# A change to a kernel

A Trainium2 kernel in raw Bass for eight cores. Each change is traced through the code before it is run; then its result is given, and at the end why.

## The inputs

From the reference program:

~~~python
D_MODEL = 1024
BATCH = 1
SEQ = 2048
DEPTH = 1
GRID_W = 64
CTX_LEN = 256
N_HEADS = 8
HEAD_DIM = 64
D_ATTN = N_HEADS * HEAD_DIM
D_HYENA = 512
HYENA_ORDER = 2
FILTER_HIDDEN = 64
POS_BANDS = 16
POS_FEATS = 1 + 2 * POS_BANDS
DECAY_TARGET = 1e-2
DECAY_FAST_PCT = 0.3
DECAY_SLOW_PCT = 1.5
D_FF = 2816
CONV_WIDTH = 3
WIN_ROWS = 8
WIN_COLS = 16
ROPE_BASE = 10000.0
RMS_EPS = 1e-6
N_BRANCHES = 2
N_MOD = 6
D_IN = 3 * D_ATTN + (HYENA_ORDER + 1) * D_HYENA + N_BRANCHES * D_MODEL
kernel_name = 'hybrid_na_hyena_convffn_dit_block'
~~~

The reference program's inputs, by name, type and shape, before any split over the cores:

~~~text
x: float32 [1, 2048, 1024]
c: float32 [1, 1024]
ctx: float32 [1, 256, 1024]
c_ctx: float32 [1024]
w_mod: float32 [1, 1024, 6144]
b_mod: float32 [1, 6144]
norm_mix_pre: float32 [1, 1024]
norm_mix_post: float32 [1, 1024]
norm_ffn_pre: float32 [1, 1024]
norm_ffn_post: float32 [1, 1024]
w_in: float32 [1, 1024, 5120]
b_in: float32 [1, 5120]
na_rpb: float32 [1, 8, 15, 31]
hy_conv_w: float32 [1, 3, 1536]
hy_conv_b: float32 [1, 1536]
hy_filt_w1: float32 [1, 33, 64]
hy_filt_b1: float32 [1, 64]
hy_filt_w2: float32 [1, 64, 64]
hy_filt_b2: float32 [1, 64]
hy_filt_w3: float32 [1, 64, 1024]
hy_filt_b3: float32 [1, 1024]
hy_sin_freq: float32 [1, 2, 64]
hy_decay: float32 [1, 2, 512]
hy_skip: float32 [1, 512]
w_o_na: float32 [1, 512, 1024]
w_o_hy: float32 [1, 512, 1024]
w_out: float32 [1, 1024, 1024]
ffn_w_up: float32 [1, 1024, 5632]
ffn_conv_w: float32 [1, 3, 5632]
ffn_conv_b: float32 [1, 5632]
ffn_w_down: float32 [1, 2816, 1024]
~~~

## The kernel

This version passes the check below. Parts that the changes do not touch are left out, as marked.

~~~python
from contextlib import ExitStack
import concourse.bass as bass
import numpy as np
from concourse import mybir
F32 = mybir.dt.float32
F32R = mybir.dt.float32r
ALU = mybir.AluOpType
ACT = mybir.ActivationFunctionType
AX = mybir.AxisListType
ds = bass.ds
P = 128
BANK = 512
CORES = 8
D_MODEL, SEQ, CTX = 1024, 2048, 256
KD = D_MODEL // P
# ... lines 16 to 18 left out
KH = D_HYENA // P
# ... lines 20 to 22 left out
RMS_EPS = 1e-6
MASKED = -1e30
OWN = SEQ // CORES
LOCAL = OWN + 2
# ... lines 27 to 37 left out
Q0, K0, V0, U0, X00, GATE0, IN_CHUNKS = 0, 4, 8, 12, 20, 24, 40
MOD_CHUNKS = 48
SH_MIX, SC_MIX, G_MIX, SH_FFN, SC_FFN, G_FFN = (KD * i for i in range(6))
BLK = OWN
NFFT = 2 * BLK
# ... lines 43 to 49 stand in the diff
_at = 0
for _name, _n in (("b_in", 40), ("b_mod", 48), ("mix_pre", 8), ("mix_post", 8), ("ffn_pre", 8), ("ffn_post", 8),
                  ("hy_w0", 12), ("hy_w1", 12), ("hy_w2", 12), ("hy_b", 12), ("skip", 4),
                  ("ff_w0", 44), ("ff_w1", 44), ("ff_w2", 44), ("ff_b", 44)):
    VEC[_name] = _at
    _at += _n
N_VEC = _at
EDGE, OWN_BLK, SIDE, SIGN = 0, 2, 2 + BLOCKS, 2 + 3 * BLOCKS
N_COREC = SIGN + 2
class Core:
# ... lines 60 to 66 stand in the diff
        return ctx.enter_context(nc.sbuf_tensor(f"{tag}_{name}", shape, dt))
    def ps(name, shape):
        return ctx.enter_context(nc.psum_tensor(f"{tag}_{name}", shape, F32))
    def sem(name):
        s = ctx.enter_context(nc.semaphore(f"{tag}_{name}"))
        sems.append(s)
        return s
    sb.tag = tag
# ... lines 75 to 88 left out
def setup_phase(nc, core):
    d = core.d
    with ExitStack() as ctx:
        sb, ps, sem, sems = scope(nc, ctx, "setup")
        const_in = sem("const_in")
        with nc.Block() as block:
            @block.sync
            def _(sp):
                sp.dma_start(core.vec[:, :], d["vec"]).then_inc(const_in, 16)
                sp.dma_start(core.corec[:, :], d["corec"]).then_inc(const_in, 16)
                sp.dma_start(core.mean[:, :], d["mean"]).then_inc(const_in, 16)
# ... lines 100 to 106 stand in the diff
    magic = float(1.5 * 2 ** 23)
    pi_below = 3.1415925
    N_T = SEQ // P
    CHAIN = 7
# ... lines 111 to 117 stand in the diff
        w3 = sb("w3", [P, 2 * D_HYENA])
        sines = sb("sines", [P, 2, half])
        hid = sb("hid", [P, 4])
        decay = sb("decay", [P, 2, D_HYENA])
        neg_t = sb("neg_t", [P, 2, N_T])
        drop = sb("drop", [P, 2, N_T])
# ... lines 124 to 126 left out
        wm = sb("wm", [P, WM, KD // 2, BANK])
        mod_row = sb("mod_row", [2, MOD1 * P])
        dec = sb("dec", [P, 4, D_HYENA])
        kc = sb("kc", [P, 2, 2, D_HYENA])
        kabs = sb("kabs", [P, KABS, D_HYENA])
# ... lines 132 to 140 stand in the diff
        ps_n = ps("ps_n", [P, BANK])
        x_in = [sem(f"x_in{h}") for h in range(2)]
        xl_in = [sem(f"xl_in{b}") for b in range(XL)]
        wm_in = [sem(f"wm_in{m}") for m in range(WM)]
        kc_stored = [sem(f"kc_stored{b}") for b in range(2)]
        x_sq, x_used, xl_sq, xl_used, ms_done, eps_added, rooted, rs_done = (
            sem(n) for n in ("x_sq", "x_used", "xl_sq", "xl_used", "ms_done", "eps_added", "rooted", "rs_done"))
        z_in, const_in, next_x = sem("z_in"), sem("const_in"), sem("next_x")
        ready, mm_layer, layer, wrap = (sem(n) for n in ("ready", "mm_layer", "layer", "wrap"))
        silu, wm_used, mod_mm, mod_out, mod_flip, mod_done = (sem(n) for n in ("silu", "wm_used", "mod_mm", "mod_out", "mod_flip", "mod_done"))
# ... lines 151 to 162 stand in the diff
        @block.sync
        def _(sp):
# ... lines 165 to 171 left out
            def load_mod(n):
                if n >= WM:
                    sp.wait_ge(wm_used, n - WM + 1)
# ... lines 175 to 193 left out
            sp.dma_start(core.ident[:, :], d["ident"]).then_inc(const_in, 16)
            for n in range(WM, 2 * GROUPS):
                load_mod(n)
            load_tokens(0)
            for k in range(KD):
                load_local(k)
# ... lines 200 to 207 stand in the diff
            sp.wait_ge(next_x, 16 * FIRST)
        @block.gpsimd
        def _(pool):
# ... lines 211 to 213 left out
            pool.memset(core.rs[:, :], 1.0).then_inc(ready, 1)
            pool.memset(ksum[:, :], 0.0).then_inc(ksum_done, 1)
            for n in range(2 * N_T):
                pool.wait_ge(kabs_done, n + 1)
                pool.wait_ge(ksum_done, n + 1)
                nc.gpsimd.tensor_tensor(ksum[:, :], ksum[:, :], kabs[:, n % KABS, :], ALU.add).then_inc(ksum_done, 1)
                k = SUMS.get(n - 1, 0)
# ... lines 221 to 227 stand in the diff
                if g >= 2:
                    pe.wait_ge(mod_out, g - 1)
                for h in range(2):
                    n = 2 * g + h
                    pe.wait_ge(wm_in[n % WM], 16 * (n // WM) + 16)
                    for k in range(KD // 2):
                        last = nc.tensor.matmul(ps_s[0:2, g % 2, :], core.cond[:, KD // 2 * h + k, :], wm[:, n % WM, k, :],
                                                start=(h == 0 and k == 0), stop=(h == 1 and k == KD // 2 - 1))
                    last.then_inc(wm_used, 1)
                pe.wait_ge(wm_used, 2 * g + 2)
                pe.sem_inc(mod_mm, 1)
# ... lines 239 to 244 left out
            def tile(n):
                t, s = divmod(n, 2)
                if t % (N_T // 2) == 0:
                    c = t // (N_T // 2)
                    if s == 0:
                        pe.wait_ge(layer, 3 + c)
                    else:
                        pe.wait_ge(moved[c], 16)
# ... lines 253 to 259 left out
            pe.wait_ge(silu, 1)
            for c in range(2):
# ... lines 262 to 269 stand in the diff
                    last = nc.tensor.matmul(ps_n[row:row + 32, 0:n], core.mean[:, 0:32], xl[:, k % XL, ds(lo, n)], start=(k == 0), stop=(k == KD - 1))
                last.then_inc(xl_used, 1)
            pe.wait_ge(layer, 4)
# ... lines 273 to 286 stand in the diff
                    for m in range(PER):
                        last = nc.tensor.matmul(mean_square[:, m:m + 1], xsum[:, ds(P * m, P)], core.mean[:, 0:1], start=True, stop=True)
                    last.then_inc(ms_done, 1)
            pe.wait_ge(ksum_done, 2 * N_T + 1)
            pe.wait_ge(eps_added, 2)
# ... lines 292 to 295 left out
        def _(act):
            def square(k):
                if k % (KD // 2) == 0:
                    act.wait_ge(x_in[k // (KD // 2)], 16)
# ... lines 300 to 308 stand in the diff
            def modulation(g):
                act.wait_ge(mod_mm, g + 1)
                nc.scalar.activation(mod_row[:, ds(BANK * g, BANK)], ps_s[0:2, g % 2, :], ACT.Copy).then_inc(mod_out, 1)
            act.wait_ge(z_in, 16 * N_Z)
            nc.scalar.activation(core.cond[:, :, :], cond[:, :, :], ACT.Silu).then_inc(silu, 1)
            def sine(n, c):
                act.wait_ge(wrap, CHAIN * (2 * n + c + 1))
                at = ds(quarter * c, quarter)
                if n == 0:
                    nc.scalar.activation(h1[:, at], turns[:, at], ACT.Sin).then_inc(layer, 1)
                    return
                nc.scalar.activation(h1[64:, at], turns[64:, at], ACT.Sin).then_inc(turned, 1)
                nc.scalar.activation(sines[0:64, 0, at], turns[0:64, at], ACT.Sin).then_inc(layer, 1)
                act.wait_ge(turned, c + 1)
                act.dma_start(sines[0:64, 1, at], h1[64:, at]).then_inc(moved[c], 16)
            sine(0, 0)
            modulation(0)
            sine(0, 1)
            modulation(1)
            act.wait_ge(const_in, 16 * N_CONST)
# ... lines 329 to 335 stand in the diff
                if n >= 4:
                    act.wait_ge(kc_done, n - 3)
                nc.scalar.activation(dec[:, n % 4, :], decay[:, s, :], ACT.Exp, bias=drop[:, s, t:t + 1], scale=neg_t[:, s, t:t + 1]).then_inc(dec_done, 1)
            def magnitudes(n):
                act.wait_ge(kc_done, n + 1)
                if n >= KABS:
                    act.wait_ge(ksum_done, n - KABS + 2)
                nc.scalar.activation(kabs[:, n % KABS, :], kc[:, n // 2 % 2, n % 2, :], ACT.Abs).then_inc(kabs_done, 1)
            def store(t):
                if t < 2:
                    for s in range(2):
                        act.wait_ge(kc_done, 2 * t + s + 1)
                        act.dma_start(d["kc"][BLOCKS * (1 - s), t], kc[:, t % 2, s, :]).then_inc(kc_stored[t % 2], 16)
# ... lines 349 to 353 left out
            for n in range(2 * N_T + LAG):
                if n < 2 * N_T:
                    decays(n)
                if n >= 5 and n % 2 == 1:
# ... lines 358 to 373 stand in the diff
            act.wait_ge(next_stored, 16)
        @block.vector
        def _(dve):
            done = [0]
            def chain(ins):
# ... lines 379 to 385 stand in the diff
                    at = ds(quarter * c, quarter)
                    y, w = h2[:, at], turns[:, at]
                    dve.wait_ge(mm_layer, 2 * n + c + 1)
                    if n:
                        dve.wait_ge(layer, c + 1)
# ... lines 391 to 397 left out
            for t in range(N_T):
                r, b = t // 2, t % 2
                for s in range(2):
                    n = 2 * t + s
                    if n == FLIP_AT + 2:
                        dve.wait_ge(mod_flip, 1)
# ... lines 404 to 409 stand in the diff
                    if t in (2, 3):
# ... lines 411 to 420 left out
                dve.wait_ge(part, t if t > 2 else 2)
# ... lines 422 to 438 stand in the diff
    d, vec, u, x_group = core.d, core.vec, core.u, core.x_group
# ... lines 440 to 459 stand in the diff
        block_ctx = ExitStack()
        block = block_ctx.enter_context(nc.Block())
        jobs = [(g, c) for g in range(GROUPS) for c in range(CHUNKS)]
# ... lines 463 to 473 left out
        def target(g, c, lo, hi):
            q, second = divmod(c, 2)
# ... lines 476 to 483 stand in the diff
                    sp.dma_start(x_group[:, g % 2, k, :], d["x"][k][:, ds(BANK * g, BANK)]).then_inc(x_in[g - 2][k], 16)
        @block.gpsimd
        def _(pool):
# ... lines 487 to 494 stand in the diff
                    pool.wait_ge(x_used, KD * (g - 1) + k)
                    nc.gpsimd.tensor_tensor(xsum[:, :], xsum[:, :], sq[:, k % 2, :], ALU.add).then_inc(x_used, 1)
# ... lines 497 to 504 stand in the diff
                pe.wait_ge(x_used, KD * g)
                for m in range(PER):
                    last = nc.tensor.matmul(ms[:, PER * g + m:PER * g + m + 1], xsum[:, ds(P * m, P)], core.mean[:, 0:1], start=True, stop=True)
                last.then_inc(ms_done, 1)
# ... lines 509 to 512 left out
            pe.wait_ge(ones_set, 1)
# ... lines 514 to 543 left out
        def _(act):
            def high(g, k):
# ... lines 546 to 548 left out
                nc.scalar.activation(act_hi[:, slot(g, k), :], x_group[:, g % 2, k, :], ACT.Identity, bias=col[:, 1, k:k + 1]).then_inc(act_hi_done, 1)
            def square(g, k):
                if g >= 2:
                    act.wait_ge(x_in[g - 2][k], 16)
                if k == 0:
                    if g >= 2:
                        act.wait_ge(ms_done, g - 1)
                    nc.scalar.activation(xsum[:, :], x_group[:, g % 2, k, :], ACT.Square).then_inc(x_used, 1)
                    return
                if k >= 3:
                    act.wait_ge(x_used, KD * (g - 1) + k - 1)
                elif g >= 2:
# ... lines 561 to 577 stand in the diff
                nc.scalar.activation(target(g, c, 0, BANK), acc[:, j % BANKS, :], ACT.Identity, bias=const[:, 0, c:c + 1],
                                     scale=vec[:, VEC["hy_w2"] + c:VEC["hy_w2"] + c + 1]).then_inc(centre, 1)
# ... lines 580 to 586 stand in the diff
                    nc.scalar.activation(rs[:, g + 1, :], rs[:, g + 1, :], ACT.Sqrt).then_inc(rooted, 1)
                if c == SPREAD_AT:
                    for k in range(KD):
# ... lines 590 to 599 stand in the diff
                for m in range(PER):
                    nc.vector.tensor_scalar(diag[:, ds(P * m, P)], core.ident[:, :], src[:, m:m + 1], None, ALU.mult).then_inc(diag_done, 1)
            def scale(g, k):
                t = x_group[:, g % 2, k, :]
                nc.vector.scalar_tensor_tensor(t, t, col[:, 0, k:k + 1], rs_all[:, :], ALU.mult, ALU.mult).then_inc(scaled, 1)
            def low(g, k):
                dve.wait_ge(act_hi_done, KD * g + k + 1)
                nc.vector.scalar_tensor_tensor(act_lo[:, slot(g, k), :], x_group[:, g % 2, k, :], col[:, 1, k:k + 1],
                                               act_hi[:, slot(g, k), :].bitcast(F32), ALU.add, ALU.subtract).then_inc(act_lo_done, 1)
# ... lines 609 to 615 stand in the diff
                    else:
                        dve.wait_ge(own_step, last_of[q])
# ... lines 618 to 647 stand in the diff
                steps[0] += 1
            def conv(j):
                g, c = jobs[j]
                q, second = divmod(c, 2)
# ... lines 652 to 655 left out
                after(stt(o[:, 1:], x[:, 0:BANK - 1], taps("hy_w1", c), o[:, 1:], ALU.mult, ALU.add))
                if g:
                    old = carry[:, (g - 1) % 2, c, :]
                    after(stt(o[:, 0:1], old[:, 1:2], taps("hy_w1", c), o[:, 0:1], ALU.mult, ALU.add))
                dve.wait_ge(conv_step, steps[0])
                if g:
                    after(stt(o[:, 0:2], old, taps("hy_w0", c), o[:, 0:2], ALU.mult, ALU.add))
                else:
                    after(tt(o[:, 1:2], o[:, 1:2], const[:, 1, c:c + 1], ALU.subtract))
                if g == GROUPS - 1:
                    end, new = target(g, c, BANK, BANK + 1), carry[:, g % 2, c, :]
                    after(nc.vector.tensor_scalar(end, new[:, 1:2], taps("hy_w1", c), const[:, 3, c:c + 1], ALU.mult, ALU.add))
                    dve.wait_ge(conv_step, steps[0])
                    after(stt(end, new[:, 0:1], taps("hy_w0", c), end, ALU.mult, ALU.add))
                stt(o[:, 2:], x[:, 0:BANK - 2], taps("hy_w0", c), o[:, 2:], ALU.mult, ALU.add).then_inc(conv_done, 1)
                if second:
                    width = BANK + (1 if g == GROUPS - 1 else 0)
                    mine = u[:, q, ds(BANK * g, width)]
# ... lines 674 to 685 stand in the diff
                    dve.wait_ge(ms_done, g + 1)
                    nc.vector.tensor_scalar(rs[:, g + 1, :], ms[:, ds(PER * (g + 1), PER)], RMS_EPS, None, ALU.add).then_inc(eps_added, 1)
                    dve.wait_ge(rooted, g + 1)
                    nc.vector.reciprocal(rs[:, g + 1, :], rs[:, g + 1, :]).then_inc(rs_done, 1)
                    dve.wait_ge(rs_done, g + 1)
                    diagonal(g + 1, rs[:, g + 1, :])
                if g < GROUPS - 1 and c == SPREAD_AT:
                    dve.wait_ge(spread, g + 2)
                    for k in range(KD):
# ... lines 695 to 701 stand in the diff
def hyena_phase(nc, core):
    d, vec, u = core.d, core.vec, core.u
# ... lines 704 to 708 left out
    with ExitStack() as ctx:
        sb, ps, sem, sems = scope(nc, ctx, "hy")
# ... lines 711 to 723 left out
        u_own = core.u_own
        x_own, w_own = sb("x_own", [P, KD, NQ]), sb("w_own", [P, WQ, KD, P])
        pick, col = sb("pick", [P, 2, P]), sb("col", [P, 3, KD])
# ... lines 727 to 732 left out
            sem(n) for n in ("flipped", "ut_done", "spec_mm", "even_out", "spec_done", "k_step", "prods", "pool_prods", "summed"))
# ... lines 734 to 739 stand in the diff
        block_ctx = ExitStack()
        block = block_ctx.enter_context(nc.Block())
        flat = lambda t: t.rearrange("p f c -> p (f c)")
        work = [("half", 0)] + [w for i in range(1, HALVES) for w in (("half", i), ("block", BLOCKS - i))]
        made = {w: n + 1 for n, w in enumerate(work)}
# ... lines 745 to 879 left out
        def _(dve):
            sign, minus = core.corec[:, SIGN:SIGN + 1], core.corec[:, SIGN + 1:SIGN + 2]
            re, im = slice(0, 2), slice(2, 4)
            tt = nc.vector.tensor_tensor
            def spectrum(n, dst):
# ... lines 885 to 887 left out
                tt(dst[:, 0:FT:2, :], even[:, n % 2, :, :], odd, ALU.add).then_inc(spec_done, 1)
                tt(dst[:, 1:FT:2, :], even[:, n % 2, :, :], odd, ALU.subtract).then_inc(spec_done, 1)
            nc.vector.tensor_scalar(col[:, 2, :], core.mod[:, SC_MIX:SC_MIX + KD, 0], 1.0, None, ALU.add).then_inc(cols, 1)
# ... lines 891 to 896 stand in the diff
            for k in range(KD):
                nc.vector.scalar_tensor_tensor(x_own[:, k, :], x_own[:, k, :], col[:, 0, k:k + 1], own[:, QB - 1, 0:NQ], ALU.mult, ALU.mult
                                               ).then_inc(own_scaled, 1)
            spectrum(0, spec_d[:, 0, :, :])
            for i in range(1, HALVES):
# ... lines 902 to 916 left out
                for n, a, b in ((0, re, re), (2, re, im), (3, im, re)) + (((1, im, im),) if i % 2 else ()):
                    tt(prod[:, i % 2, n, :], flat(us[:, a, :]), flat(ks[:, b, :]), ALU.mult).then_inc(prods, 1)
            y_im = flat(total[:, im, :])
            dve.wait_ge(prods, by_vector(BLOCKS))
            dve.wait_ge(summed, 4 * (BLOCKS - 1))
            for n in range(2):
                if n:
                    dve.wait_ge(last_summed, 1)
                tt(y_im, y_im, prod[:, BLOCKS % 2, 2 + n, :], ALU.add).then_inc(last_summed, 1)
            dve.wait_ge(ends_in, 32 * BLOCKS)
            tt(ends[:, 0, :], ends[:, 0, :], ends[:, 1, :], ALU.add).then_inc(corr_step, 1)
# ... lines 928 to 933 stand in the diff
                dve.wait_ge(scaled, q + 1)
                dve.wait_ge(inv_mm, q + 1)
                nc.vector.scalar_tensor_tensor(core.y_hy[:, q, :], sums[:, q // 2, q % 2, 0:LOCAL], core.rnorm[:, q:q + 1], u_own[:, q, :],
# ... lines 937 to 939 left out
        def _(pool):
            re, im = slice(0, 2), slice(2, 4)
            y_re, y_im = flat(total[:, re, :]), flat(total[:, im, :])
            tt = nc.gpsimd.tensor_tensor
# ... lines 944 to 970 left out
class Ring:
    def __init__(self, nc, sb, sem, slots, before=0):
        self.nc, self.slots, self.before = nc, slots, before
# ... lines 974 to 979 left out
        self.hi_done, self.ready, self.used = sem("w_hi_done"), sem("w_ready"), sem("w_used")
    def load(self, sp, c, src, used=None):
        if c >= self.slots:
            sp.wait_ge(self.used, c - self.slots + 1 if used is None else used)
        sp.dma_start(self.raw[:, c % self.slots, :, :], src).then_inc(self.come[c % self.slots], 16)
    def split_hi(self, act, c, there=None):
        slot = c % self.slots
        if there is None:
            act.wait_ge(self.come[slot], 16 * ((c - self.before) // self.slots) + 16)
        self.nc.scalar.activation(self.hi[:, slot, :, :], self.raw[:, slot, :, :] if there is None else there, ACT.Copy).then_inc(self.hi_done, 1)
    def split_lo(self, pool, c, there=None):
        slot = c % self.slots
        pool.wait_ge(self.hi_done, c + 1)
        self.nc.gpsimd.tensor_tensor(self.lo[:, slot, :, :], self.raw[:, slot, :, :] if there is None else there,
                                     self.hi[:, slot, :, :].bitcast(F32), ALU.subtract).then_inc(self.ready, 1)
def local_phase(nc, core):
    d, vec, mod, corec = core.d, core.vec, core.mod, core.corec
    NQ = REACH
    BANKS = 6
    WM = 5
    MOD1, MOD2 = G_MIX, MOD_CHUNKS
    GROUPS = (MOD2 - MOD1) * P // BANK
    PER = BANK // P
    with ExitStack() as ctx:
        sb, ps, sem, sems = scope(nc, ctx, "loc")
        ring = Ring(nc, sb, sem, 4)
# ... lines 1006 to 1015 left out
        col = sb("col", [P, 2, 3, KD])
# ... lines 1017 to 1028 left out
        ones_set, mod_step, mod_mm, mod_done = (sem(n) for n in ("ones_set", "mod_step", "mod_mm", "mod_done"))
        part_in = [sem(f"part_in{b}") for b in range(2)]
        qp_in = sem("qp_in")
        cols, spread, rs_copied, scaled, act_hi_done, act_lo_done = (
            sem(n) for n in ("cols", "spread", "rs_copied", "scaled", "act_hi_done", "act_lo_done"))
# ... lines 1034 to 1037 left out
        banks, before, user, at_bank = [], [], {}, 0
# ... lines 1039 to 1062 left out
        def _(sp):
            sp.dma_start(pick[:, :, :], d["pick"][:, 0:3, :]).then_inc(pick_in, 16)
            def load(c):
                ring.load(sp, c, d["w_in"][order[c]], last_job[c - ring.slots] + 1 if c >= ring.slots else 0)
# ... lines 1067 to 1087 left out
        def _(pe):
# ... lines 1089 to 1106 left out
            def modulation(g):
                pe.wait_ge(mod_step, KD * (g + 1))
                for n in range(PER):
                    last = nc.tensor.matmul(ms[:, 0, PER * g + n:PER * g + n + 1], mod_sum[:, g % 2, ds(P * n, P)], ones[:, :], start=True, stop=True)
                last.then_inc(mod_mm, 1)
# ... lines 1112 to 1208 left out
        def _(dve):
            nc.vector.tensor_scalar(q_bias[:, :], vec[:, VEC["b_in"] + Q0:VEC["b_in"] + Q0 + KH], HEAD_DIM ** -0.5, None, ALU.mult).then_inc(q_biased, 1)
# ... lines 1211 to 1215 left out
                nc.vector.tensor_tensor(col[:, m, 0, :], col[:, m, 2, :], vec[:, VEC["mix_pre"]:VEC["mix_pre"] + KD], ALU.mult).then_inc(cols, 1)
            win_halves = lambda n: x_win[:, n, :].rearrange("p (h t) -> p h t", h=2)
            def scale(n):
                if n < KD:
                    dve.wait_ge(x_in[n], 16)
                    nc.vector.scalar_tensor_tensor(win_halves(n), win_halves(n), col[:, 0, 0, n:n + 1], ms[:, :, 0:HALF_WIN], ALU.mult, ALU.mult
                                                   ).then_inc(scaled, 1)
                else:
                    dve.wait_ge(rs_copied, 1)
                    dve.wait_ge(c_in, 16)
                    nc.vector.scalar_tensor_tensor(x_ctx[:, n - KD, :], x_ctx[:, n - KD, :], col[:, 1, 0, n - KD:n - KD + 1], rs_ctx[:, :],
                                                   ALU.mult, ALU.mult).then_inc(scaled, 1)
# ... lines 1228 to 1241 left out
            tt = nc.vector.tensor_tensor
# ... lines 1243 to 1266 left out
                nc.vector.tensor_scalar(o, x[:, 1:LOCAL + 1], at("hy_w1"), at("hy_b"), ALU.mult, ALU.add).then_inc(x0_step, 1)
                dve.wait_ge(x0_step, 3 * n + 2)
                nc.vector.scalar_tensor_tensor(o, x[:, 0:LOCAL], at("hy_w0"), o, ALU.mult, ALU.add).then_inc(x0_step, 1)
                dve.wait_ge(x0_step, 3 * n + 3)
                nc.vector.scalar_tensor_tensor(o, x[:, 2:LOCAL + 2], at("hy_w2"), o, ALU.mult, ALU.add).then_inc(x0_done, 1)
# ... lines 1272 to 1292 left out
def attention_phase(nc, core):
    d, vec = core.d, core.vec
# ... lines 1295 to 1299 left out
    with ExitStack() as ctx:
        sb, ps, sem, sems = scope(nc, ctx, "att")
# ... lines 1302 to 1316 left out
        core.early = sb("early", [P, EARLY, KD, P])
# ... lines 1318 to 1459 left out
        def dest(pt, u, bank):
            h, a = divmod(u, TILES)
            cols, buf = slice(P * a, P * a + P), pt[:, h % 2, :, :]
# ... lines 1463 to 1600 left out
def merge_phase(nc, core):
    d, vec, mod, corec = core.d, core.vec, core.mod, core.corec
    BANKS = 6
    N_W = 2 * KD
    with ExitStack() as ctx:
        sb, ps, sem, sems = scope(nc, ctx, "merge")
        ring = core.ring
# ... lines 1608 to 1612 left out
        sq, table_ahead = sb("sq", [P, 2, LOCAL]), sb("table_ahead", [P, 1])
        rs, col = core.rs_mix, core.col
# ... lines 1615 to 1621 left out
        cols, in_split_hi, in_split_lo, gates_on, mixed_done, mix_hi_done, mix_lo_done = (
            sem(n) for n in ("cols", "in_split_hi", "in_split_lo", "gates_on", "mixed_done", "mix_hi_done", "mix_lo_done"))
        evac, squared, ms_mm, eps_added, rooted, rs_done, scaled, x1_done = (
# ... lines 1625 to 1652 left out
        def _(pe):
# ... lines 1654 to 1665 left out
            def mean_square(m, n):
# ... lines 1667 to 1753 left out
def up_phase(nc, core):
    d, vec = core.d, core.vec
    BANKS = 8
    N = 2 * FF_CHUNKS
    with ExitStack() as ctx:
        sb, ps, sem, sems = scope(nc, ctx, "up")
        ring = core.ring
# ... lines 1761 to 1764 left out
        corec, branch, x1, norm_col, rs = core.corec, core.branch, core.x1, core.col, core.rs_mix
# ... lines 1766 to 1771 left out
        col = lambda name, c: vec[:, VEC[name] + c:VEC[name] + c + 1]
# ... lines 1773 to 1828 left out
        def _(dve):
            def scale(n):
                nc.vector.scalar_tensor_tensor(branch[:, n, :], x1[:, n, :], norm_col[:, 0, n:n + 1], rs[:, 1, :], ALU.mult, ALU.mult).then_inc(normed, 1)
# ... lines 1832 to 1843 left out
            def low(k):
                dve.wait_ge(hid_hi, k + 1)
                nc.vector.tensor_tensor(core.hid_lo[:, k, :], hid[:, k % 2, :], core.hid_hi[:, k, :].bitcast(F32), ALU.subtract).then_inc(hid_lo, 1)
# ... lines 1847 to 1866 left out
def down_phase(nc, core):
    d, vec, mod = core.d, core.vec, core.mod
    with ExitStack() as ctx:
        sb, ps, sem, sems = scope(nc, ctx, "down")
        ring = core.ring
        S, mm_done, base = ring.slots, ring.used, 2 * KD + 2 * FF_CHUNKS
        out = sb("out", [P, KD, OWN])
        sq = sb("sq", [P, KD, OWN])
        rs = sb("rs", [P, OWN])
        gain, table_ahead = sb("gain", [P, KD]), sb("table_ahead", [P, 1])
        acc = ps("acc", [P, KD, BANK])
        out_mm, evac, squared, ms_done, eps_added, rooted, rs_done, gained, scaled, final = (
# ... lines 1879 to 1948 left out
def layer_program(nc, d):
    core = Core(nc, d)
    core.raw, core.low = {}, {}
    d["kc"] = nc.dram_tensor("scratch_kc", (HALVES, 2, P, D_HYENA), F32).ap()
    d["kc_next"] = nc.dram_tensor("scratch_kc_next", (1, D_HYENA), F32).ap()
    with ExitStack() as ctx:
        def sb(stack, name, shape, dt=F32):
            return stack.enter_context(nc.sbuf_tensor(name, shape, dt))
        core.out_stored = ctx.enter_context(nc.semaphore("out_stored"))
        core.vec, core.corec = sb(ctx, "vec", [P, N_VEC]), sb(ctx, "corec", [P, N_COREC])
        core.mod, core.rnorm = sb(ctx, "mod", [P, MOD_CHUNKS, 2]), sb(ctx, "rnorm", [P, KH])
        core.mean, core.ident = sb(ctx, "mean", [P, P]), sb(ctx, "ident", [P, P])
        core.cond, core.rs = sb(ctx, "cond", [P, KD, 2]), sb(ctx, "rs", [P, BANK])
        setup_phase(nc, core)
        with ExitStack() as s:
# ... lines 1964 to 1967 left out
            core.low["kv"], = views(("kv_lo", [P, KH * WIN + KEY_TILES * D_ATTN], F32R))
            core.x1, core.ffn_hi, core.ffn_lo, core.rs_mix, core.col = views(
                ("x1", [P, KD, LOCAL]), ("ffn_hi", [P, KD, LOCAL], F32R), ("ffn_lo", [P, KD, LOCAL], F32R), ("rs_mix", [P, 2, LOCAL]), ("col", [P, 4, KD]))
# ... lines 1971 to 1977 stand in the diff
            core.x0_proj = sb(s, "x0_proj", [P, KH, REACH])
            core.y_na = core.x0_proj[:, :, 0:LOCAL]
            hyena_phase(nc, core)
            core.low["kx"], core.low["q"], core.low["q_rot"] = views(*((f"{name}_lo", shape, F32R) for name, shape in KEPT))
# ... lines 1982 to 1989 left out
            sb_ring, _ps, sem_ring, _sems = scope(nc, s, "ring")
# ... lines 1991 to 2018 left out
def shared_constants():
# ... lines 2020 to 2025 left out
    low = np.arange(NFFT // 4) + 0.5
# ... lines 2027 to 2037 left out
def core_constants(c):
    f = np.float32
    a = {}
    corec = np.zeros((P, N_COREC), f)
# ... lines 2042 to 2063 left out
    for i, ch in enumerate(np.tile(HEAD_ORDER, 2)):
# ... lines 2065 to 2093 left out
def laid_out(x, c, ctx, c_ctx, w_mod, b_mod, norm_mix_pre, norm_mix_post, norm_ffn_pre, norm_ffn_post,
# ... lines 2095 to 2100 left out
    def cols(v):
# ... lines 2102 to 2122 left out
    a["w_in"] = tiles(in_order(w_in[0]))
# ... lines 2124 to 2150 left out
~~~

## The check

Each version is built for the chip and then run in the instruction-level simulator with its race detector on. The run must end, and the outputs must be finite and agree with the reference within bounds. A version can fail by a data race, a semaphore race, a deadlock, NaN or inf, wrong values, a read of memory that it has not written, or a refusal by the build. The simulator fills memory that was never written with NaN and refuses most reads of bytes that still belong to an earlier tile.

## Change 1, to the kernel above

~~~diff
--- before.py
+++ after.py
@@ -43,7 +43,7 @@
 BLOCKS = SEQ // BLK
 HALVES = BLOCKS + 1
 FT = NFFT // P
-FIRST = 2
+FIRST = 8
 EARLY = 2
 HEAD_ORDER = np.arange(HEAD_DIM).reshape(2, 2, 16).transpose(1, 0, 2).reshape(-1)
 VEC = {}
@@ -60,7 +60,7 @@
     def __init__(self, nc, dram):
         self.nc, self.d = nc, dram
     def first_weights(self, c):
-        return self.u[:, 0, ds(KD * P * c, KD * P)].rearrange("p (k c) -> p k c", c=P)
+        return self.u[:, c // 2, ds(KD * P * (c % 2), KD * P)].rearrange("p (k c) -> p k c", c=P)
 def scope(nc, ctx, tag):
     sems = []
     def sb(name, shape, dt=F32):
@@ -100,7 +100,7 @@
                 sp.wait_ge(const_in, 48)
         clear(nc, sems)
 def filter_phase(nc, core):
-    d = core.d
+    d, vec, col = core.d, core.vec, core.norm_col
     half, quarter = SEQ, SEQ // 2
     two_pi_1, two_pi_2 = 6.28125, 0.0019350051879882812
     two_pi_3 = float(np.float64(2 * np.pi) - two_pi_1 - two_pi_2)
@@ -111,7 +111,7 @@
     FEATS = 2 * POS_BANDS + 1
     MOD1 = 2 * KD
     GROUPS, PER = MOD1 * P // BANK, BANK // P
-    WM, XL, KABS, LAG = 4, 2, 4, 3
+    WM, XL, KABS, LAG, SQ = 4, 3, 4, 3, 4
     with ExitStack() as ctx:
         sb, ps, sem, sems = scope(nc, ctx, "filt")
         z, w1, w2 = sb("z", [2 * FEATS, half]), sb("w1", [2 * FEATS, P]), sb("w2", [P, P])
@@ -132,9 +132,9 @@
         ksel = sb("ksel", [P, 2, D_HYENA])
         knext = sb("knext", [1, D_HYENA])
         ksum = sb("ksum", [P, D_HYENA])
-        sq, xsum = sb("sq", [P, 2, BANK]), sb("xsum", [P, BANK])
+        sq, xsum = sb("sq", [P, SQ, BANK]), sb("xsum", [P, BANK])
         xl = sb("xl", [P, XL, WIN + CTX])
-        rs = core.rs_first
+        rs, diag = sb("rs", [P, PER]), core.diag_first
         ps_h = ps("ps_h", [P, half])
         ps_s = ps("ps_s", [P, 2, BANK])
         ps_m = ps("ps_m", [P, BANK])
@@ -151,12 +151,14 @@
         zeroed, turned, tile_mm, dec_done, kc_done, kabs_done, ksum_done, part, sel_done, next_stored = (
             sem(n) for n in ("zeroed", "turned", "tile_mm", "dec_done", "kc_done", "kabs_done", "ksum_done", "part", "sel_done", "next_stored"))
         norm_mm, norm_done = sem("norm_mm"), sem("norm_done")
+        consts, cols, diag_done = sem("consts"), sem("cols"), sem("diag_done")
         moved = [sem(f"moved{c}") for c in range(2)]
         N_Z, N_CONST = 1 + 3 * 2 + 1, 2 + 2 + 3
         sel0 = lambda r: core.corec[:, SIDE + r:SIDE + r + 1]
         sel1 = lambda r: core.corec[:, SIDE + BLOCKS + r:SIDE + BLOCKS + r + 1]
         SUMS = {2 * k + 10: k for k in range(KD)}
-        MEAN_AT, FLIP_AT, LOCAL_AT = 28, 6, 12
+        MOD_AT = {6: 2, 10: 3}
+        MEAN_AT, FLIP_AT, LOCAL_AT = 28, 14, 14
         mean_square = ps_m[:, ds(2 * MOD1, PER)]
         block_ctx = ExitStack()
         block = block_ctx.enter_context(nc.Block())
@@ -200,8 +202,10 @@
             for h in range(2):
                 sp.wait_ge(x_in[h], 16)
             load_tokens(1)
+            sp.wait_ge(layer, 4)
+            for c in range(2):
+                sp.wait_ge(moved[c], 16)
             for c in range(FIRST):
-                sp.wait_ge(kabs_done, 2 * N_T - 6 + 2 * c)
                 sp.dma_start(core.first_weights(c), d["w_in"][U0 + c]).then_inc(next_x, 16)
             for h in range(2):
                 sp.wait_ge(x_in[h], 32)
@@ -221,7 +225,7 @@
                 if k:
                     pool.wait_ge(x_sq, k)
                     pool.wait_ge(x_used, k)
-                    nc.gpsimd.tensor_tensor(xsum[:, :], xsum[:, :], sq[:, k % 2, :], ALU.add).then_inc(x_used, 1)
+                    nc.gpsimd.tensor_tensor(xsum[:, :], xsum[:, :], sq[:, k % SQ, :], ALU.add).then_inc(x_used, 1)
         @block.tensor
         def _(pe):
             def modulation(g):
@@ -262,8 +266,6 @@
                 modulation(c)
                 pe.wait_ge(layer, c + 1)
                 filter_layer(1, c)
-            for g in range(2, GROUPS):
-                modulation(g)
             def local_squares(k):
                 pe.wait_ge(xl_sq, k + 1)
                 for row, lo, n in ((0, 0, HALF_WIN), (32, HALF_WIN, HALF_WIN), (64, WIN, CTX)):
@@ -273,14 +275,16 @@
             pe.wait_ge(ready, 3)
             for n in range(2 * N_T):
                 tile(n)
+                if n in MOD_AT:
+                    modulation(MOD_AT[n])
                 if n == FLIP_AT:
                     pe.wait_ge(mod_out, GROUPS)
                     pe.wait_ge(const_in, 16 * N_CONST)
                     for c in range(MOD1):
                         last = nc.tensor.transpose(ps_m[:, 2 * c:2 * c + 2], mod_row[:, P * c:P * c + P], core.ident[0:2, 0:2])
                     last.then_inc(mod_flip, 1)
-                if n % 2 == 0 and 0 <= (n - LOCAL_AT) // 2 < KD:
-                    local_squares((n - LOCAL_AT) // 2)
+                if n % 2 == 0 and 0 <= (n - LOCAL_AT - 2) // 2 < KD:
+                    local_squares((n - LOCAL_AT - 2) // 2)
                 if n == MEAN_AT:
                     pe.wait_ge(mod_done, 1)
                     pe.wait_ge(x_used, KD)
@@ -300,9 +304,9 @@
                 if k == 0:
                     nc.scalar.activation(xsum[:, :], core.x_group[:, 0, 0, :], ACT.Square).then_inc(x_used, 1)
                     return
-                if k >= 3:
-                    act.wait_ge(x_used, k - 1)
-                nc.scalar.activation(sq[:, k % 2, :], core.x_group[:, 0, k, :], ACT.Square).then_inc(x_sq, 1)
+                if k > SQ:
+                    act.wait_ge(x_used, k - SQ + 1)
+                nc.scalar.activation(sq[:, k % SQ, :], core.x_group[:, 0, k, :], ACT.Square).then_inc(x_sq, 1)
             def local_square(k):
                 act.wait_ge(xl_in[k % XL], 32 * (k // XL) + 32)
                 nc.scalar.activation(xl[:, k % XL, :], xl[:, k % XL, :], ACT.Square).then_inc(xl_sq, 1)
@@ -329,7 +333,6 @@
             nc.scalar.activation(decay[:, :, :], decay[:, :, :], ACT.Abs).then_inc(ready, 1)
             sine(1, 0)
             sine(1, 1)
-            modulation(2)
             act.wait_ge(ready, 3)
             def decays(n):
                 t, s = divmod(n, 2)
@@ -358,16 +361,17 @@
                     store((n - 5) // 2)
                 if n >= LAG:
                     magnitudes(n - LAG)
-                if n == 1:
-                    modulation(GROUPS - 1)
+                if n - 2 in MOD_AT:
+                    modulation(MOD_AT[n - 2])
                 if n in SUMS:
                     square(SUMS[n])
                 if n % 2 == 1 and 0 <= (n + 1 - LOCAL_AT) // 2 < KD:
                     local_square((n + 1 - LOCAL_AT) // 2)
+            act.wait_ge(eps_added, 1)
+            nc.scalar.activation(rs[:, :], rs[:, :], ACT.Sqrt).then_inc(rooted, 1)
             for t in range((2 * N_T + LAG - 6) // 2 + 1, N_T):
                 store(t)
             act.wait_ge(eps_added, 2)
-            nc.scalar.activation(rs[:, :], rs[:, :], ACT.Sqrt).then_inc(rooted, 1)
             nc.scalar.activation(core.rs[:, :], core.rs[:, :], ACT.Sqrt).then_inc(rooted, 1)
             for b in range(2):
                 act.wait_ge(kc_stored[b], 16 * (N_T // 2 + 1))
@@ -379,7 +383,21 @@
                 ins.then_inc(wrap, 1)
                 done[0] += 1
                 dve.wait_ge(wrap, done[0])
+            tt = nc.vector.tensor_tensor
+            const, b_in = core.const, vec[:, VEC["b_in"] + U0:VEC["b_in"] + U0 + 2 * KH]
+            per_chunk = lambda name: vec[:, VEC[name]:VEC[name] + 2 * KH]
             dve.memset(w3[FILTER_HIDDEN:, :], 0.0).then_inc(zeroed, 1)
+            tt(const[:, 0, :], per_chunk("hy_w0"), per_chunk("hy_w1"), ALU.add).then_inc(consts, 1)
+            tt(const[:, 1, :], per_chunk("hy_w0"), b_in, ALU.mult)
+            tt(const[:, 2, :], per_chunk("hy_w2"), b_in, ALU.mult)
+            dve.wait_ge(consts, 1)
+            tt(const[:, 0, :], const[:, 0, :], per_chunk("hy_w2"), ALU.add).then_inc(consts, 1)
+            dve.wait_ge(consts, 2)
+            tt(const[:, 0, :], const[:, 0, :], b_in, ALU.mult).then_inc(consts, 1)
+            dve.wait_ge(consts, 3)
+            tt(const[:, 0, :], const[:, 0, :], per_chunk("hy_b"), ALU.add).then_inc(consts, 1)
+            dve.wait_ge(consts, 4)
+            tt(const[:, 3, :], const[:, 0, :], const[:, 2, :], ALU.subtract)
             dve.memset(sines[FILTER_HIDDEN:, :, :], 1.0).then_inc(ready, 1)
             for n in range(2):
                 for c in range(2):
@@ -404,6 +422,14 @@
                         nc.vector.tensor_tensor(core.mod[:, 0:MOD1, :], ps_m[:, 0:2 * MOD1].rearrange("p (c v) -> p c v", v=2),
                                                 core.vec[:, VEC["b_mod"]:VEC["b_mod"] + MOD1].unsqueeze(2).broadcast_to((P, MOD1, 2)), ALU.add
                                                 ).then_inc(mod_done, 1)
+                        dve.wait_ge(mod_done, 1)
+                        nc.vector.tensor_scalar(col[:, 2, :], core.mod[:, SC_MIX:SC_MIX + KD, 0], 1.0, None, ALU.add).then_inc(cols, 1)
+                        nc.vector.tensor_copy(col[:, 1, :], core.mod[:, SH_MIX:SH_MIX + KD, 0]).then_inc(cols, 1)
+                        dve.wait_ge(cols, 1)
+                        tt(col[:, 0, :], col[:, 2, :], vec[:, VEC["mix_pre"]:VEC["mix_pre"] + KD], ALU.mult).then_inc(cols, 1)
+                    if n == 2 * N_T - 1:
+                        dve.wait_ge(ms_done, 1)
+                        nc.vector.tensor_scalar(rs[:, :], mean_square, RMS_EPS, None, ALU.add).then_inc(eps_added, 1)
                     dve.wait_ge(tile_mm, n + 1)
                     if t >= 2:
                         dve.wait_ge(kabs_done, n - 3)
@@ -422,17 +448,19 @@
                 if t == 2:
                     nc.vector.scalar_tensor_tensor(knext[:, :], kc[0:1, b, 1, :], sel0(r)[0:1, :], knext[:, :], ALU.mult, ALU.add)
                 nc.vector.scalar_tensor_tensor(ksel[:, b, :], kc[:, b, 1, :], sel1(r), ksel[:, b, :], ALU.mult, ALU.add).then_inc(sel_done, 1)
-            dve.wait_ge(ms_done, 1)
-            nc.vector.tensor_scalar(rs[:, :], mean_square, RMS_EPS, None, ALU.add).then_inc(eps_added, 1)
             dve.wait_ge(xl_used, KD)
             nc.vector.tensor_scalar(core.rs[0:64, 0:HALF_WIN], ps_n[0:64, 0:HALF_WIN], RMS_EPS, None, ALU.add)
             nc.vector.tensor_scalar(core.rs[64:96, 0:CTX], ps_n[64:96, 0:CTX], RMS_EPS, None, ALU.add).then_inc(eps_added, 1)
             dve.wait_ge(rooted, 1)
             nc.vector.reciprocal(rs[:, :], rs[:, :]).then_inc(rs_done, 1)
+            dve.wait_ge(rs_done, 1)
+            for m in range(PER):
+                nc.vector.tensor_scalar(diag[:, ds(P * m, P)], core.ident[:, :], rs[:, m:m + 1], None, ALU.mult).then_inc(diag_done, 1)
             dve.wait_ge(norm_mm, 1)
             nc.vector.reciprocal(core.rnorm[:, :], ps_n[:, 0:KH]).then_inc(norm_done, 1)
             dve.wait_ge(norm_done, 1)
-            dve.wait_ge(rs_done, 1)
+            dve.wait_ge(diag_done, PER)
+            dve.wait_ge(cols, 3)
         block_ctx.close()
         clear(nc, sems)
 def hyena_input_phase(nc, core):
@@ -440,20 +468,20 @@
     CHUNKS = 2 * KH
     GROUPS, PER = SEQ // BANK, BANK // P
     SLOTS_X, BANKS, OUTER = 14, 6, 2
-    SQ_AT, MEAN_AT, SPREAD_AT = (0, 1), 4, 5
+    SQ_AT, MEAN_AT, SPREAD_AT = (0, 1, 2, 3), 4, 5
     with ExitStack() as ctx:
         sb, ps, sem, sems = scope(nc, ctx, "hyin")
         act_hi, act_lo = sb("act_hi", [P, SLOTS_X, BANK], F32R), sb("act_lo", [P, SLOTS_X, BANK], F32R)
         ring = Ring(nc, sb, sem, CHUNKS, FIRST)
         conv_v, carry = sb("conv_v", [P, 2, BANK + 1]), sb("carry", [P, 2, CHUNKS, 2])
         sq, xsum = sb("sq", [P, 2, BANK]), sb("xsum", [P, BANK])
-        diag, all_ones, rs = sb("diag", [P, BANK]), sb("all_ones", [P, P]), sb("rs", [P, GROUPS, PER])
-        col, const = sb("col", [P, 3, KD]), sb("const", [P, 4, CHUNKS])
+        diag, all_ones, rs = core.diag_first, sb("all_ones", [P, P]), sb("rs", [P, GROUPS, PER])
+        col, const = core.norm_col, core.const
         acc = ps("acc", [P, BANKS, BANK])
         rs_all, ms = ps("rs_all", [P, BANK]), ps("ms", [P, BANK])
         x_in = [[sem(f"x_in{g}_{k}") for k in range(KD)] for g in range(2, GROUPS)]
-        ones_set, cols, consts, x_sq, x_used, ms_done, eps_added, rooted, rs_done, diag_done, spread = (
-            sem(n) for n in ("ones_set", "cols", "consts", "x_sq", "x_used", "ms_done", "eps_added", "rooted", "rs_done", "diag_done", "spread"))
+        ones_set, x_sq, x_used, ms_done, eps_added, rooted, rs_done, diag_done, spread = (
+            sem(n) for n in ("ones_set", "x_sq", "x_used", "ms_done", "eps_added", "rooted", "rs_done", "diag_done", "spread"))
         scaled, act_hi_done, act_lo_done, act_used = (sem(n) for n in ("scaled", "act_hi_done", "act_lo_done", "act_used"))
         mm_done, centre, carried, conv_step, conv_done, u_done, padded, own_step, own_rs_done = (
             sem(n) for n in ("mm_done", "centre", "carried", "conv_step", "conv_done", "u_done", "padded", "own_step", "own_rs_done"))
@@ -476,8 +504,6 @@
             return conv_v[:, q % 2, lo:hi] if second else u[:, q, BANK * g + lo:BANK * g + hi]
         @block.sync
         def _(sp):
-            for c in range(FIRST, CHUNKS):
-                ring.load(sp, c, d["w_in"][U0 + c])
             for g in range(2, GROUPS):
                 for k in range(KD):
                     sp.wait_ge(act_lo_done, KD * (g - 2) + k + 1)
@@ -487,8 +513,6 @@
             pool.memset(all_ones[:, :], 1.0).then_inc(ones_set, 1)
             for c in range(FIRST):
                 ring.split_lo(pool, c, core.first_weights(c))
-            for c in range(FIRST, CHUNKS):
-                ring.split_lo(pool, c)
             for g in range(1, GROUPS):
                 for k in range(1, KD):
                     pool.wait_ge(x_sq, (KD - 1) * (g - 1) + k)
@@ -497,8 +521,8 @@
         @block.tensor
         def _(pe):
             def spread_rms(g):
-                pe.wait_ge(diag_done, PER * (g + 1))
                 if g:
+                    pe.wait_ge(diag_done, PER * g)
                     pe.wait_ge(scaled, KD * g)
                 nc.tensor.matmul(rs_all[:, :], all_ones[:, :], diag[:, :], start=True, stop=True).then_inc(spread, 1)
             def mean_square(g):
@@ -561,17 +585,15 @@
                     act.wait_ge(x_used, KD * (g - 1))
                 nc.scalar.activation(sq[:, k % 2, :], x_group[:, g % 2, k, :], ACT.Square).then_inc(x_sq, 1)
             ring.split_hi(act, 0, core.first_weights(0))
-            act.wait_ge(cols, 3)
             for k in range(KD):
                 high(0, k)
-                if k == 0:
-                    ring.split_hi(act, 1, core.first_weights(1))
-            for c in range(FIRST, CHUNKS):
-                ring.split_hi(act, c)
-            act.wait_ge(consts, 5)
+                if k + 1 < FIRST:
+                    ring.split_hi(act, k + 1, core.first_weights(k + 1))
             for j, (g, c) in enumerate(jobs):
                 q, second = divmod(c, 2)
                 act.wait_ge(mm_done, j + 1)
+                if g == 0 and not second:
+                    act.wait_ge(ring.ready, c + 2)
                 if second and KH * g + q >= 2:
                     act.wait_ge(u_done, KH * g + q - 1)
                 nc.scalar.activation(carry[:, g % 2, c, :], acc[:, j % BANKS, BANK - 2:BANK], ACT.Copy).then_inc(carried, 1)
@@ -580,7 +602,7 @@
                 if g == GROUPS - 1:
                     continue
                 if c in SQ_AT:
-                    for k in range(KD // 2 * SQ_AT.index(c), KD // 2 * SQ_AT.index(c) + KD // 2):
+                    for k in range(2 * SQ_AT.index(c), 2 * SQ_AT.index(c) + 2):
                         square(g + 1, k)
                 if c == MEAN_AT:
                     act.wait_ge(eps_added, g + 1)
@@ -590,10 +612,8 @@
                         high(g + 1, k)
         @block.vector
         def _(dve):
-            mod, tt = core.mod, nc.vector.tensor_tensor
-            per_chunk = lambda name: vec[:, VEC[name]:VEC[name] + CHUNKS]
+            tt = nc.vector.tensor_tensor
             taps = lambda name, c: vec[:, VEC[name] + c:VEC[name] + c + 1]
-            b_in = vec[:, VEC["b_in"] + U0:VEC["b_in"] + U0 + CHUNKS]
             def diagonal(g, src):
                 if g:
                     dve.wait_ge(spread, g)
@@ -609,7 +629,7 @@
             made, last_of = [0], {}
             def own_tokens(q, g):
                 own = core.u_own[:, q, :]
-                for j in range(2 * g - 1 if g else 0, 2 * g + 1 if g < GROUPS - 1 else BLOCKS):
+                for j in range(2 * g - 1 if g else 0, 2 * g + 1):
                     part, mine = u[:, q, ds(BLK * j, LOCAL)], core.corec[:, OWN_BLK + j:OWN_BLK + j + 1]
                     if j == 0:
                         nc.vector.tensor_scalar(own, part, mine, None, ALU.mult).then_inc(own_step, 1)
@@ -618,30 +638,12 @@
                         nc.vector.scalar_tensor_tensor(own, part, mine, own, ALU.mult, ALU.add).then_inc(own_step, 1)
                     made[0] += 1
                     last_of[q] = made[0]
-            diagonal(0, core.rs_first)
-            nc.vector.tensor_scalar(col[:, 2, :], mod[:, SC_MIX:SC_MIX + KD, 0], 1.0, None, ALU.add).then_inc(cols, 1)
-            nc.vector.tensor_copy(col[:, 1, :], mod[:, SH_MIX:SH_MIX + KD, 0]).then_inc(cols, 1)
-            dve.wait_ge(cols, 2)
-            tt(col[:, 0, :], col[:, 2, :], vec[:, VEC["mix_pre"]:VEC["mix_pre"] + KD], ALU.mult).then_inc(cols, 1)
-            dve.wait_ge(cols, 3)
             dve.wait_ge(spread, 1)
             scale(0, 0)
             for k in range(KD):
                 if k + 1 < KD:
                     scale(0, k + 1)
                 low(0, k)
-            tt(const[:, 0, :], per_chunk("hy_w0"), per_chunk("hy_w1"), ALU.add).then_inc(consts, 1)
-            tt(const[:, 1, :], per_chunk("hy_w0"), b_in, ALU.mult)
-            tt(const[:, 2, :], per_chunk("hy_w2"), b_in, ALU.mult)
-            dve.wait_ge(consts, 1)
-            tt(const[:, 0, :], const[:, 0, :], per_chunk("hy_w2"), ALU.add).then_inc(consts, 1)
-            dve.wait_ge(consts, 2)
-            tt(const[:, 0, :], const[:, 0, :], b_in, ALU.mult).then_inc(consts, 1)
-            dve.wait_ge(consts, 3)
-            tt(const[:, 0, :], const[:, 0, :], per_chunk("hy_b"), ALU.add).then_inc(consts, 1)
-            dve.wait_ge(consts, 4)
-            tt(const[:, 3, :], const[:, 0, :], const[:, 2, :], ALU.subtract).then_inc(consts, 1)
-            nc.vector.reciprocal(core.rs[:, :], core.rs[:, :]).then_inc(own_rs_done, 1)
             steps = [0]
             def after(ins):
                 ins.then_inc(conv_step, 1)
@@ -674,12 +676,14 @@
                     dve.wait_ge(conv_done, j + 1)
                     dve.wait_ge(conv_step, steps[0])
                     tt(mine, mine, conv_v[:, q % 2, 0:width], ALU.mult).then_inc(u_done, 1)
-                    dve.wait_ge(u_done, KH * g + q + 1)
+                    if g < GROUPS - 1:
+                        dve.wait_ge(u_done, KH * g + q + 1)
                     if g == 0:
                         for edge in (0, SEQ + 1):
                             dve.memset(u[:, q, edge:edge + 1], 0.0).then_inc(padded, 1)
                         dve.wait_ge(padded, 2 * q + 2)
-                    own_tokens(q, g)
+                    if g < GROUPS - 1:
+                        own_tokens(q, g)
             for j, (g, c) in enumerate(jobs):
                 conv(j)
                 if g < GROUPS - 1 and c == MEAN_AT:
@@ -695,7 +699,7 @@
                         scale(g + 1, k)
                     for k in range(KD):
                         low(g + 1, k)
-            dve.wait_ge(own_step, BLOCKS * KH)
+            nc.vector.reciprocal(core.rs[:, :], core.rs[:, :]).then_inc(own_rs_done, 1)
             dve.wait_ge(own_rs_done, 1)
         block_ctx.close()
         clear(nc, sems)
@@ -734,6 +738,7 @@
         last_summed = sem("last_summed")
         firsts, firsts_out, corr_step, inv_mm, scaled, y_done = (
             sem(n) for n in ("firsts", "firsts_out", "corr_step", "inv_mm", "scaled", "y_done"))
+        own_step = sem("own_step")
         pick_in, own_in, cols, spread, own_scaled, own_done, own_mm, own_out = (
             sem(n) for n in ("pick_in", "own_in", "cols", "spread", "own_scaled", "own_done", "own_mm", "own_out"))
         w_own_in = [sem(f"w_own_in{b}") for b in range(WQ)]
@@ -891,6 +896,12 @@
             nc.vector.tensor_copy(col[:, 1, :], core.mod[:, SH_MIX:SH_MIX + KD, 0]).then_inc(cols, 1)
             dve.wait_ge(cols, 2)
             nc.vector.tensor_tensor(col[:, 0, :], col[:, 2, :], vec[:, VEC["mix_pre"]:VEC["mix_pre"] + KD], ALU.mult).then_inc(cols, 1)
+            for n, j in enumerate(range(BLOCKS - 3, BLOCKS)):
+                for q in range(KH):
+                    if n:
+                        dve.wait_ge(own_step, KH * (n - 1) + q + 1)
+                    nc.vector.scalar_tensor_tensor(u_own[:, q, :], u[:, q, ds(BLK * j, LOCAL)], core.corec[:, OWN_BLK + j:OWN_BLK + j + 1], u_own[:, q, :],
+                                                   ALU.mult, ALU.add).then_inc(own_step, 1)
             dve.wait_ge(own_in, 16)
             dve.wait_ge(spread, 1)
             dve.wait_ge(cols, 3)
@@ -928,6 +939,7 @@
             dve.wait_ge(corr_step, 1)
             dve.wait_ge(firsts_out, 1)
             tt(corr[:, :], corr[:, :], ends[:, 0, :], ALU.mult).then_inc(corr_step, 1)
+            dve.wait_ge(own_step, 3 * KH)
             for q in range(KH):
                 nc.vector.tensor_scalar(u_own[:, q, :], u_own[:, q, :], vec[:, VEC["skip"] + q:VEC["skip"] + q + 1], None, ALU.mult).then_inc(scaled, 1)
             for q in range(KH):
@@ -1971,7 +1983,8 @@
             core.u = sb(s, "u", [P, KH, SEQ + 2])
             core.u_own = core.y_hy = sb(s, "u_own", [P, KH, LOCAL])
             with ExitStack() as t:
-                core.rs_first, core.x_group = sb(t, "rs_first", [P, BANK // P]), sb(t, "x_group", [P, 2, KD, BANK])
+                core.diag_first, core.x_group = sb(t, "diag_first", [P, BANK]), sb(t, "x_group", [P, 2, KD, BANK])
+                core.norm_col, core.const = sb(t, "norm_col", [P, 3, KD]), sb(t, "const", [P, 4, 2 * KH])
                 filter_phase(nc, core)
                 hyena_input_phase(nc, core)
             core.gates = sb(s, "gates", [P, 2 * KD, LOCAL])
~~~

### Trace

1. Hunks in order.
   - FIRST goes 2→8, and `first_weights` spreads over `u[:, c // 2]`.
   - Filter sizes: XL 3, SQ 4, local `rs`, `diag_first`. New semaphores are `consts`, `cols`, `diag_done`.
   - MOD_AT {6:2, 10:3}, FLIP_AT 14, LOCAL_AT 14.
   - SP waits for `layer` and `moved` before the weight loads.
   - Pool and ACT use `sq` modulo SQ. PE moves modulations and local squares. ACT moves modulations and the first Sqrt.
   - DVE makes `const`, `col`, `rs` and `diag` in the filter phase.
   - Input phase: ring fully fed from `u`, SQ_AT has four entries, a `ring.ready` wait on ACT, and removed column, constant and diagonal work. Own tokens of the last group move to hyena with a new `own_step`.
   - Allocation: `diag_first`, `norm_col`, `const`.

2. `first_weights`: c=0 is `u[:,0,0:1024]`, c=3 is `u[:,1,1024:2048]`, c=7 is `u[:,3,1024:2048]`. The shape is [P,4,2050], so all are in bounds and disjoint. Eight DMAs each add 16 to `next_x`, and SP waits for 128, the full total.

3. Could a filter buffer still live in `u`? Lines 124 to 126, which hold some allocations, are left out. SP now waits `layer` 4 (all four Sin steps that count on it) and both `moved` (DMA reads of `h1`). Sin is the last reader of `turns`. These waits cover the layer scratch that the printed code shows; no printed buffer is placed on `u`.

4. When may ACT overwrite the weights in `u`? Job (0,0) writes `target`, in `u[:,0]`. ACT first waits `ring.ready` ≥ 2, so pool has finished reading chunks 0 and 1. Job c=2 waits 4, and c=6 waits 8. Odd chunks write `conv_v`, and the DVE product and edge memsets come after the same q's centre write. ACT's own reads are covered because pool waits `hi_done` c+1. No weight row is overwritten early.

5. Do the splits deadlock? ACT issues split 0, then high(0,k) and split k+1 for k=0..6, and high(0,7). DVE's scale needs only `spread` 1. PE's `spread_rms(0)` needs `all_ones` and the diagonal made before the phase. Pool handles eight splits, then sums. `ready` reaches 8. `ring.load` and waits on `come` vanish together, so nothing waits on an unfed semaphore. How Ring sizes `raw` is in left-out lines.

6. `sq` with four slots: k=1,2,3,4 use slots 1,2,3,0 for the first time. k=5 reuses slot 1 and waits `x_used` ≥ 2, reached when pool added k=1. k=7 waits 4, after k=3. The formula `k - SQ + 1` is exact.

7. Modulation: PE does group 2 after tile 6 and ACT evacuates at trip 8. Group 3 follows tile 10, with ACT at trip 12. PE's `mod_out` g-1 is 1 then 2, already met by groups 0 and 1. Flip after tile 14 waits `mod_out` 4, and of `kc_done` ACT trip 12 needs only 10. DVE waits `mod_flip` at n=16. SP's last `load_mod(7)` waits `wm_used` 4, supplied by groups 0 and 1. The cycle is absent.

8. Local squares: ACT k at trip 2k+13 (13..27), PE k at n=16+2k (16..30), so all eight occur. Load k≥3 needs `xl_used` k-2, by PE at n=2k+10. ACT's trip 2k+13 comes later, and tile 2k+10 depends on older ACT trips. PE's n=16 needs ACT trip 13, which needs `kc_done` 11. No loop of waits.

9. Mean: PE at n=28 waits `x_used` 8, from pool index 25, which needs `kabs_done` 26. ACT does that magnitude at trip 28 after `kc_done` 26, and DVE gets there from tiles ≤25. DVE at n=31 waits `ms_done` 1, issued after tile 28, then adds eps. `mod_done` orders the earlier read of `ps_m`. ACT waits `eps_added` 1 after its loop, and DVE needs only `rooted` 1 for `rs`. The second Sqrt waits 2. Clear.

10. Is `core.ident` loaded before DVE builds `diag`? DVE has no `const_in` wait, but at n=16 it waited `mod_flip`, raised by PE after `const_in` 112. The other operand waits `rs_done` 1. The transitive edge closes it.

11. `col`: `col[:,0]` reads `col[:,2]`, whose increment is the first on `cols`, so waiting 1 suffices. DVE waits 3 at the end. `const`: each step waits for the prior write. `const[:,2]` is without an increment but precedes instructions whose completion is awaited, and VectorE is strict FIFO by the Trainium skill's PSUM page. `const[:,3]` is likewise followed by many awaited operations.

12. Diagonal groups ≥1: `diagonal(g)` waits `spread` g, then adds 4 to `diag_done`. PE waits 4g, matching the removed group 0.

13. SQ_AT: squares 0..7 come in pairs at c=0..3, and `SQ_AT.index(c)` gives 6,7 at c=3. DVE consumes `ms_done` after conv c=4. PE's call of `mean_square` is in left-out lines. If it stood before job 3 it would hang, since ACT's c=3 squares need `mm_done` of that job; a place tied to MEAN_AT=4 works. The printed lines do not show a fault.

14. Own tokens: g=0 takes j=0, g=1 takes 1,2, g=2 takes 3,4; hyena takes 5,6,7. j=7 reads 1792..2049, inside 2050. Waits for n=1, q=0 are `own_step` ≥ 1, and n=2, q=3 needs 8. The later scaling waits 12. The final `own_step` and `u_done` increments in the input phase precede the reciprocal on the same queue, whose `own_rs_done` is awaited before close.

15. Space: `sq` gains 4096 bytes, `xl` one slot, `diag_first` 2048. The total includes left-out allocations, so it cannot be formed. New operands are SBUF or legal single-PSUM inputs on VectorE.

16. The riskiest access is ACT writing `u` over unsplit weights, closed by `act.wait_ge(ring.ready, c + 2)`. Remaining doubts are PE's left-out placement and space. No fault follows from printed lines, so a pass is expected.

Verdict before the run: it passes the check (chance of passing: 77 in 100).

### Result

The version passed the check. It also gave the right result on a Trainium2 chip.

## Why change 1 passed

A near version deadlocked:

~~~text
DeadlockException: Deadlock detected!
simulate(): machine quiescent with 24 timeline(s) still parked — deadlock:
  core 0 I-1064: parked on SemWait { wait: SyncWait { sync_type: semaphore, id: 189, ant_name: Some("hyin_act_lo_done"), wait_mode: sem_ge_imm, wait_value: Some(1), wait_reg: None }, receive_overhead_ns: 0 }
  core 0 I-1101: parked on SemWait { wait: SyncWait { sync_type: semaphore, id: 159, ant_name: Some("hyin_w_hi_done"), wait_mode: sem_ge_imm, wait_value: Some(2), wait_reg: None }, receive_overhead_ns: 35 }
[cut]
~~~

From that version to this one:

~~~diff
--- before.py
+++ after.py
@@ -639,4 +639,10 @@
                     made[0] += 1
                     last_of[q] = made[0]
+            dve.wait_ge(spread, 1)
+            scale(0, 0)
+            for k in range(KD):
+                if k + 1 < KD:
+                    scale(0, k + 1)
+                low(0, k)
             steps = [0]
             def after(ins):
~~~

Once group 0's preparation moved, the part that had to stay in the input phase was its scaling and low halves. The kept lines are `dve.wait_ge(spread, 1)`, `scale(0, 0)` and the loop calling `scale(0, k + 1)` and `low(0, k)`. They bring `scaled` and `act_lo_done` to 8 each. `spread` reaches 1 without a wait on `diag_done`, because the diagonal is made in the filter phase.

The near version lacks exactly these lines. Its message shows a wait for `hyin_w_hi_done` 2, which matches Pool's `split_lo` of chunk 1. That count comes from `ring.split_hi(act, k + 1, ...)` at k = 0, issued behind `high(0, 0)`. ACT most likely stops inside `high`, whose wait lines are left out. The other shown wait, `hyin_act_lo_done` 1, matches SP's `KD * (g - 2) + k + 1` for the first reload of `x_group`; with `low(0, 0)` absent, nothing reaches 1 before it. The full list is cut.

The deciding rule comes from the code and the message: a wait ends only if its count is reached by instructions already issued or by ones that can still be issued. The weights in `u` are kept separately by `act.wait_ge(ring.ready, c + 2)`.

The trace in hindsight. The forecast was right. Step 5 decided the point that the near version breaks: it orders split 0, each `high`, each next split, and says that scale needs only `spread` 1. It does not follow `low` or `act_lo_done`, the count SP needs for reloads. Step 4 closes the overwrite of weights in `u` correctly. Step 3 rested partly on left-out filter allocations, step 5 on the Ring constructor, step 13 on the unprinted place of PE's `mean_square` call, and step 15 on an unformed space total. The pass settles those doubts for this version.

To carry over. When preparation work moves to an earlier phase, list each semaphore the old block raised and check that every remaining wait, on every engine, still has an increment that does not itself stand behind that wait.
